# A change to a kernel

A Trainium2 kernel in raw Bass. Each change is traced through the code before it is run; then its result is given, and at the end why.

## The inputs

From the reference program:

~~~python
D_MODEL = 1024
BATCH = 1
SEQ = 256
DEPTH = 2
D_FF = 2816
FFN_HALF = 0.5
DN_HEAD_DIM = 128
DN_HEADS = D_MODEL // 128
DN_WIDTH = DN_HEADS * DN_HEAD_DIM
DN_CONV = 4
DN_CHUNK = 64
SB_HEAD_DIM = 128
SB_HEADS = D_MODEL // 128
SB_WIDTH = SB_HEADS * SB_HEAD_DIM
SB_BLOCK = 128
IN_SIZES = (3 * DN_WIDTH, DN_WIDTH, DN_HEADS, DN_HEADS, SB_WIDTH, SB_WIDTH, SB_WIDTH, D_MODEL, D_MODEL)
N_IN = 4 * DN_WIDTH + 2 * DN_HEADS + 3 * SB_WIDTH + 2 * D_MODEL
RMS_EPS = 1e-6
L2_EPS = 1e-6
GRID_W = 64
Q_BLOCK = 128
ROPE_THETA = 10000.0
EPS = 1e-6
MLA_HEADS = 6
MLA_NOPE = 64
MLA_ROPE = 32
MLA_V = 64
MLA_Q_RANK = 256
MLA_KV_RANK = 128
GQA_HEADS = 6
GQA_KV_HEADS = 2
GQA_DIM = 64
GMLP_GROUPS = 4
GMLP_DIM = 64
GMLP_CHUNK = 128
W_A = MLA_HEADS * MLA_V
W_B = GQA_HEADS * GQA_DIM
W_C = GMLP_GROUPS * GMLP_DIM
D_MIX = W_A + W_B + W_C
IN_SPLITS = (MLA_Q_RANK, MLA_KV_RANK, MLA_ROPE, W_B, GQA_KV_HEADS * GQA_DIM, GQA_KV_HEADS * GQA_DIM, 2 * W_C)
D_IN = 1568
MEM_HEADS = 4
def setup_inputs(seed=0):
    out = dict(first_inputs(seed))
    for name, value in second_inputs(seed + 1).items():
        if name != "x":
            out[name + "_2"] = value
    return out
def setup_inputs(seed=0):
    import zlib
    import numpy as np
    out = dict(_drawn_inputs(seed))
    spreads = {}
    factors = {'mla_q_norm_2': 3.368,
     'gqa_q_norm_2': 4.169,
     'gqa_k_norm_2': 4.681,
     'gmlp_v_norm_2': 3.744,
     'gmlp_b_s_2': 4.189,
     'mem_x_norm_2': 8.0,
     'mem_kv_norm_2': 8.0,
     'ffn_conv_b_2': 8.0}
    for name, (base, spread) in spreads.items():
        noise = np.random.default_rng([zlib.crc32(name.encode()), seed]).standard_normal(out[name].shape)
        drawn = base * np.exp(spread * noise) if base else spread * noise
        out[name] = __import__('jax').numpy.asarray(drawn.astype(out[name].dtype))
    for name, factor in factors.items():
        out[name] = (out[name] * factor).astype(out[name].dtype)
    return out
~~~

## The kernel

This version passes the check below. Parts that the changes do not touch are left out, as marked.

~~~python
from contextlib import ExitStack
from itertools import chain
import numpy as np
import concourse.bass as bass
from concourse import mybir
F32 = mybir.dt.float32
F32R = mybir.dt.float32r
ALU = mybir.AluOpType
ACT = mybir.ActivationFunctionType
AX_X = mybir.AxisListType.X
P = 128
D = 1024
S = 256
ST = S // P
KB = D // P
# ... lines 16 to 19 left out
RING = 3
UNIT = 2048
# ... lines 22 to 24 left out
H = P // 2
# ... lines 26 to 35 left out
MLA_H, GQA_H = 6, 6
MLA_DK, NOPE, ROPE = 96, 64, 32
MIX2_UNITS = 9 + 4 + 4 + 2 + 2
LAYER2_TURNS = (MIX2_UNITS + FFN_UNITS) // RING
# ... lines 40 to 49 stand in the diff
    _w += CONST_W.get(_name, 128)
CONST_TOTAL = _w
def constants():
    c = np.zeros((P, CONST_TOTAL), np.float32)
    def put(name, value):
        at, w = CONST_AT[name]
        c[:value.shape[0], at:at + value.shape[1]] = value
# ... lines 57 to 61 left out
    rot = np.zeros((P, P), np.float32)
    rot[np.arange(1, P, 2), np.arange(0, P, 2)] = -1.0
    rot[np.arange(0, P, 2), np.arange(1, P, 2)] = 1.0
    put("rot", rot)
    put("chunk", ((j // CHUNK == i // CHUNK) & (j <= i)).astype(np.float32))
    put("half", np.tile(np.eye(H, dtype=np.float32), (2, 1)))
# ... lines 68 to 71 left out
    before = (j < i).astype(np.float32)
# ... lines 73 to 75 left out
    def table(d_rot):
        t = np.arange(S, dtype=np.float32)
        row, col = np.floor(t / 64), t % 64
        n = d_rot // 4
        inv = (np.float32(10000.0) ** (-np.arange(n, dtype=np.float32) / np.float32(n))).astype(np.float32)
        ang = np.concatenate([row[:, None] * inv, col[:, None] * inv], axis=-1).astype(np.float32)
        return np.repeat(np.cos(ang), 2, axis=1).T.astype(np.float32), np.repeat(np.sin(ang), 2, axis=1).T.astype(np.float32)
# ... lines 83 to 88 stand in the diff
    put("scan", np.broadcast_to((np.arange(S) % CHUNK != 0).astype(np.float32), (P, S)))
    return c
class Steps:
    def __init__(self, names):
        self.names = list(names)
        assert len(set(self.names)) == len(self.names)
        self.count = len(self.names)
    def at(self, stage, name):
        return self.count * stage + (self.names.index(name) + 1)
class Own:
    def __init__(self, eng, sem):
        self.eng, self.sem, self.n = eng, sem, 0
    def restart(self):
        self.eng.sem_clear(self.sem)
        self.n = 0
    def link(self, ins):
        self.n += 1
        ins.then_inc(self.sem, 1)
        self.eng.wait_ge(self.sem, self.n)
# ... lines 108 to 111 left out
DELTA_PE = Steps(["turned"] + sum([[f"p{i}"] + (["eg"] if i == 2 else []) + [f"q{i}"] for i in range(LEVELS)], [])
                 + ["uw", "kv0", "ws1", "o", "osum"])
DELTA_ACT = Steps(["blocks", "uw", "query", "osq", "ors"])
DELTA_DVE = Steps(sum([[f"p{i}", f"y{i}"] + ([f"x{i}"] if i + 1 < LEVELS else []) for i in range(LEVELS)], [])
                  + ["qdec", "s0", "v1", "osq"])
PRE_ACT = Steps(["sq", "rs"])
SB_PE = Steps(["z", "tri", "pv"])
SB_ACT = Steps(["soft", "w", "o"])
SB_DVE = Steps(["nsp", "ex", "o"])
ROWS_ACT = Steps(["ln", "eg", "high"])
ROWS_DVE = Steps(["y", "g", "beg", "low", "cols"])
ROW_LOW = 32
def scores_order(n):
# ... lines 125 to 135 stand in the diff
ME_ORDER = [f"{kind}{b}" for kind in "stv" for b in range(ME_BATCHES)]
ME_PE = Steps(ME_ORDER)
ME_ACT = Steps([f"{kind}{b}" for kind in ("e", "pt", "oh") for b in range(ME_BATCHES)])
ME_DVE = Steps(["q0", "q1"] + [f"{kind}{b}" for kind in ("mx", "pn", "ol") for b in range(ME_BATCHES)])
# ... lines 140 to 178 left out
def mix1_unit(r):
    kind, c = MIX1_ORDER[r]
    n = 128 if kind in "ba" or (kind, int(c)) == ("gb", 3) else 256
    start = {"q": 0, "k": D, "v": 2 * D, "z": 3 * D, "b": B_COL, "a": A_COL, "sq": SB_COL, "sk": SB_COL + D,
             "sv": SB_COL + 2 * D, "ga": GA_COL, "gb": GB_COL, "wa": 0, "wb": 0, "wo": 0}[kind]
# ... lines 184 to 190 stand in the diff
def build_program(nc, a, const, out):
    ctx = ExitStack()
    with ctx:
        def sb(name, shape, dt=F32):
            return ctx.enter_context(nc.sbuf_tensor("sb_" + name, shape, dt))
        def sem(name):
            return ctx.enter_context(nc.semaphore(name))
        ps = ctx.enter_context(nc.psum_tensor("ps", [P, 8, 512], F32))
        raw = sb("raw", [P, RING, UNIT])
# ... lines 200 to 203 left out
        hT_h, hT_l = (hT_both[:, i] for i in range(2))
        o_h = sb("o_h", [P, KB, S], F32R)
        o_l = sb("o_l", [P, KB, S], F32R)
        qT = sb("qT", [P, KB, S])
        kT = sb("kT", [P, KB, S])
        vT = sb("vT", [P, KB, S])
        zT = sb("zT", [P, KB, S])
        tok = sb("tok", [P, ST, D])
        sq = sb("sq", [P, 2, 512])
        rs = sb("rs", [P, 2, 512])
        decay, attn, yinv = (sb(n, [P, 512]) for n in ("decay", "attn", "yinv"))
# ... lines 215 to 234 left out
        rstd = sb("rstd", [P, 8])
        row = sb("row", [P, S])
# ... lines 237 to 249 left out
        def cc(name):
            at, w = CONST_AT[name]
            return cst[:, at:at + w]
        def over(ap, n, axis=1):
            v = ap.unsqueeze(axis)
            shape = list(v.shape)
            shape[axis] = n
            return v.to_broadcast(shape)
        def halves(bank):
# ... lines 259 to 264 stand in the diff
        result = qT[:].rearrange("p (t k) n -> p t (k n)", t=ST)
        ident = cc("ident")
        cn_h, cn_l = hT_h[:, 0:3, :], hT_l[:, 0:3, :]
        gain_rows, gain_first = sb("gain_rows", [KB, P]), sb("gain_first", [P, KB])
        start_loaded, ident_loaded = sem("start_loaded"), sem("ident_loaded")
        gain_loaded, gain_turned, gain_ready = sem("gain_loaded"), sem("gain_turned"), sem("gain_ready")
        last_scaled, last_half = sem("last_scaled"), sem("last_half")
        x_loaded = [sem("x_loaded0"), sem("x_loaded1")]
# ... lines 273 to 278 stand in the diff
        rstd_ready, xn_ready, tr_ready, hh_ready, h_ready = (sem(n) for n in ("rstd_ready", "xn_ready", "tr_ready", "hh_ready", "h_ready"))
        x_ready = sem("x_ready")
        diag_ready, row_turned, row_ready = sem("diag_ready"), sem("row_turned"), sem("row_ready")
        exact_ready, exact_high, exact_low = sem("exact_ready"), sem("exact_high"), sem("exact_low")
        unit_scaled = sem("unit_scaled")
        half_done, memory_half, gate_scaled = sem("half_done"), sem("memory_half"), sem("gate_scaled")
        sil_ready, gate_used, up_used, act_ready = (sem(n) for n in ("sil_ready", "gate_used", "up_used", "act_ready"))
        bank_free = [sem("bank_free0"), sem("bank_free1")]
        rows_act, rows_dve, rows_pe = sem("rows_act"), sem("rows_dve"), sem("rows_pe")
        pre_pe, pre_act, pre_dve = sem("pre_pe"), sem("pre_act"), sem("pre_dve")
        fr_pe, fr_act, fr_dve = sem("front_pe"), sem("front_act"), sem("front_dve")
        out_done = sem("delta_out")
        dl_pe, dl_act, dl_dve = sem("delta_pe"), sem("delta_act"), sem("delta_dve")
        sb_pe, sb_act, sb_dve = sem("sb_pe"), sem("sb_act"), sem("sb_dve")
        gates_ready = sem("gates_ready")
        merged_ready = sem("merged_ready")
        m2_pe, m2_act, m2_dve = sem("m2_pe"), sem("m2_act"), sem("m2_dve")
        me_pe, me_act, me_dve = sem("me_pe"), sem("me_act"), sem("me_dve")
        mem_loaded, mem_rstd, mem_kv = sem("mem_loaded"), sem("mem_rstd"), sem("mem_kv")
        out_ready, out_stored = sem("out_ready"), sem("out_stored")
        act_own, dve_own = sem("act_own"), sem("dve_own")
# ... lines 300 to 314 left out
        def _(sp):
            def load(b, k, src, kk, n):
                slot = k % RING
                sp.wait_ge(lo_ready, RING * b + (k + 1))
                sp.sem_inc(loads_begun, 1)
                dst = raw[:, slot, 0:kk * n].rearrange("p (k n) -> p k n", k=kk)
                sp.dma_start(dst, src).then_inc(raw_loaded[slot], 16)
            def load_heads(b, k, src):
                slot = k % RING
                sp.wait_ge(lo_ready, RING * b + (k + 1))
                sp.sem_inc(loads_begun, 1)
                dst = raw[:, slot, 0:4 * 384].rearrange("p (k j h e) -> p k j h e", k=4, j=3, h=2)
                src = src.rearrange("o (k p) (h j e) -> p (o k) h j e", p=P, h=2, j=3)
                for h in range(2):
# ... lines 329 to 334 stand in the diff
                return of_layer(w, l)[:, bass.ds(r0, n), :].rearrange("o (k p) n -> p (o k) n", p=P)
            def ffn(w_in, w_out, l, b, between=None):
                gate = lambda k, c, bb=0: load(b + bb, k, cols(w_in, l, 256 * c, 256), 8, 256)
                up = lambda k, c, bb=0: load(b + bb, k, cols(w_in, l, DFF + 256 * c, 256), 8, 256)
# ... lines 339 to 345 left out
            def rest_of_constants():
                sp.dma_start(cst[:, 2 * P:CONST_TOTAL], const[:, 2 * P:CONST_TOTAL]).then_inc(start_loaded, 16)
            def next_vectors():
                sp.wait_ge(vec_taken, 1)
                layer1_vectors(sp, 1)
            x_rows = a["x"].rearrange("o (t p) d -> p (o t) d", p=P)
            for t in range(ST):
                sp.dma_start(x[:, t, :], x_rows[:, t, :]).then_inc(x_loaded[t], 16)
            sp.dma_start(cst[:, 0:2 * P], const[:, 0:2 * P]).then_inc(ident_loaded, 16)
            for l in range(DEPTH):
                b = LAYER1_TURNS * l
                ffn("ffn1_w_in", "ffn1_w_out", l, b, rest_of_constants if l == 0 else None)
                for r in range(MIX1_UNITS):
                    kind, _, c0, n = mix1_unit(r)
# ... lines 360 to 362 left out
            with sp.Fori(0, DEPTH) as l:
                sp.wait_ge(x_ready, updates(3 * l + (3 * DEPTH - 1)))
                sp.sem_inc(loads_begun, 1)
                sp.wait_ge(vec_taken, l + DEPTH)
                sp.wait_ge(zeroed, 1)
                sp.dma_start(memx, a["mem_2"].rearrange("o (t p) d -> p (o t) d", p=P)).then_inc(mem_loaded, 16)
                sp.dma_start(attn[:].rearrange("p (g q) -> p g q", g=4),
                             of_layer("gmlp_w_s_2", l).rearrange("o g p q -> p (o g) q")).then_inc(vec_loaded, 16)
                sp.dma_start(lmat[:, 0:S], of_layer("gmlp_v_norm_2", l).partition_broadcast(P).rearrange("p o n -> p (o n)")).then_inc(vec_loaded, 16)
                for at, name, n in ((V2_MIX, "mix_norm_2", 8), (V2_CQ, "mla_q_norm_2", 2), (V2_CKV, "mla_kv_norm_2", 1),
                                    (V2_ON, "out_norm_2", 8), (V2_MEMX, "mem_x_norm_2", 8), (V2_MEMKV, "mem_kv_norm_2", 8),
                                    (V2_FFN, "ffn_norm_2", 8), (V2_CB, "ffn_conv_b_2", 44)):
                    sp.dma_start(stage[at:at + n, 0, :], of_layer(name, l).rearrange("o (r n) -> (o r) n", n=P)).then_inc(vec_loaded, 16)
                for at, name in ((V2_GQ, "gqa_q_norm_2"), (V2_GK, "gqa_k_norm_2")):
                    for half in range(2):
                        sp.dma_start(stage[at:at + 1, 0, 64 * half:64 * half + 64], of_layer(name, l)).then_inc(vec_loaded, 16)
                sp.dma_start(stage[V2_BS:V2_BS + 4, 0, :], of_layer("gmlp_b_s_2", l).rearrange("o g p -> (o g) p")).then_inc(vec_loaded, 16)
                taps = of_layer("ffn_conv_w_2", l).rearrange("o j (r n) -> (o j) r n", n=P)
                for j in range(3):
# ... lines 382 to 388 stand in the diff
                        load(b, r, cols("w_in_2", l, c0, n), 8, n)
                load(b, 7, rows("mla_w_uq_2", l, 0, 256), 2, 576)
                load(b, 8, rows("mla_w_ukv_2", l, 0, 128), 1, 768)
                for m in range(4):
                    load(b, 9 + m, cols("mem_w_kv_2", l, 256 * m, 256), 8, 256)
# ... lines 394 to 400 left out
            sp.wait_ge(x_ready, updates(6 * DEPTH - 1))
            sp.dma_start(gain_row, a["final_norm_2"].partition_broadcast(P)).then_inc(start_loaded, 16)
            for t, c in ((0, slice(0, D)), (1, slice(D // 2, D))):
                sp.wait_ge(out_ready, t + 1)
                sp.dma_start(out.rearrange("o (t p) d -> p (o t) d", p=P)[:, t, c], result[:, t, c]).then_inc(out_stored, 16)
            sp.wait_ge(out_stored, 16 * (ST + 1))
        @block.gpsimd
        def _(pool):
            pool.sem_inc(lo_ready, RING)
            for u, width in enumerate(WIDTHS):
                if u == 0:
                    continue
                slot = u % RING
                pool.wait_ge(hi_ready, u + 1)
                if u < RING:
                    pool.wait_ge(lo_ready, RING + u)
# ... lines 417 to 422 left out
        def _(pe):
# ... lines 424 to 426 left out
            def weights(k, kk, n):
                slot = k % RING
                return [w[:, slot, 0:kk * n].rearrange("p (k n) -> p k n", k=kk) for w in (hi, lo)]
# ... lines 430 to 433 left out
            def product(dst, pairs, first=True, last=True):
                n = 0
                for (ah, al), (bh, bl) in pairs:
                    for s, m in ((ah, bh), (al, bh), (ah, bl)):
                        ins = mm(dst, s, m, start=first and n == 0, stop=last and n == 3 * len(pairs) - 1)
                        n += 1
                return ins
# ... lines 441 to 494 left out
            def unscaled_part(b, k, bank, q, k0, k1):
# ... lines 496 to 498 left out
                for t in range(ST):
                    tt_ = slice(t * P, (t + 1) * P)
# ... lines 501 to 636 left out
                def tile(buf, c, p):
                    i, t = probs[p]
                    return buf[:, 2 * c + i, t * P:(t + 1) * P]
# ... lines 640 to 752 left out
            def stick(l, c):
                g = NPAIR * l + c
                wa = lambda name: pe.wait_ge(sb_act, SB_ACT.at(g, name))
                wv = lambda name: pe.wait_ge(sb_dve, SB_DVE.at(g, name))
# ... lines 757 to 768 left out
                for i in range(2):
                    n0 = rsf[:, 384 * i:384 * i + S]
                    n1 = rsf[:, 384 * i + S:384 * (i + 1)]
# ... lines 772 to 860 left out
            def mixer2(l, b, q):
                wa = lambda name: pe.wait_ge(m2_act, M2_ACT.at(l, name))
                wv = lambda name: pe.wait_ge(m2_dve, M2_DVE.at(l, name))
                col = lambda v, k, c0, n: tuple(w[:, k, c0:c0 + n] for w in v)
# ... lines 865 to 874 left out
                pe.wait_ge(xn_ready, ST * 2 * l + ST)
                for g in range(2):
                    turn_memx(g)
                feature_part(b, 0, 0, q, 4, KB)
# ... lines 879 to 888 stand in the diff
                    arrived(b, u)
                    w = weights(u, 4, 384)
                    for j in range(3):
                        pairs = []
                        for c in range(4):
                            pairs.append((col(w, c, P * j, P), hb(4 * (u - 2) + c)))
# ... lines 895 to 906 stand in the diff
                wa("sq")
                flat = lambda v: v.rearrange("p k n -> p (k n)")
                mm(ps[:, 0, 0:S], cc("ones"), kT[:, 0, :], start=True, stop=False)
                mm(ps[:, 0, 0:S], cc("ones"), kT[:, 1, :], start=False, stop=True)
                mm(ps[:, 0, S:2 * S], cc("ones"), kT[:, 2, :], start=True, stop=True)
                mm(ps[:, 2, :], cc("halves"), flat(kT[:, 3:5, :]), start=True, stop=True)
                mm(ps[:, 3, :], cc("halves"), flat(kT[:, 5:7, :]), start=True, stop=True).then_inc(m2_pe, 1)
# ... lines 914 to 924 stand in the diff
                w = weights(7, 2, 576)
                QB, KBANK = (0, 1, 5), (4, 6, 7)
                for h in range(MLA_H):
# ... lines 928 to 934 stand in the diff
                    ins = product(ps[:, KBANK[h // 2], (h % 2) * S:(h % 2 + 1) * S], [(col(w, 0, P * h, P), (cn_h[:, 2, :], cn_l[:, 2, :]))])
                ins.then_inc(m2_pe, 1)
                wa("qa")
                for j in range(3):
# ... lines 939 to 944 stand in the diff
                    ins = product(ps[:, 2 + t, 0:384], [((cn_h[:, 2, tt_], cn_l[:, 2, tt_]), vals)])
                ins.then_inc(unit_done, 1)
                wa("kk")
                def turn_out(i):
# ... lines 949 to 970 left out
                def attention():
                    yield
                    for step in scores_order(M2_BATCHES):
                        kind, beta = step[0], int(step[1:])
                        bank = 2 * (beta % 2)
                        if kind == "s":
# ... lines 977 to 984 stand in the diff
                                    else:
                                        r = slice(64 * i, 64 * i + 64)
                                        left, right = qT[r, beta - 3, tt_], qT[r, 3, :]
                                    ins = mm(ps[:, bank + i, t * S:(t + 1) * S], left, right, start=True, stop=True)
                            ins.then_inc(m2_pe, 1)
                            if beta == 0:
                                wv("vn")
                                for t in range(ST):
                                    for g in range(4):
                                        c0 = t * S + g * 64
                                        ins = mm(ps[:, 6, c0:c0 + 64], plev[:, g * P:(g + 1) * P], yinv[:, c0:c0 + 64], start=True, stop=True)
                                ins.then_inc(m2_pe, 1)
                        elif kind == "t":
                            wa(f"e{beta}")
                            weights_out((sqf, rsf)[beta % 2], 4).then_inc(m2_pe, 1)
# ... lines 1000 to 1004 left out
                        else:
                            wa(f"pt{beta}")
                            buf = (qT[:, 4:8, :], zT[:, 0:4, :])[beta % 2]
                            for i in range(2):
                                for t in range(ST):
                                    dst = ps[:, bank, (i * ST + t) * 64:(i * ST + t + 1) * 64]
                                    for kt in range(ST):
                                        if beta < 3:
# ... lines 1013 to 1019 stand in the diff
                def mem_parts(r):
                    if r == 10:
                        wv("mix")
# ... lines 1023 to 1042 left out
            def memory(l, b, q):
                wa = lambda name: pe.wait_ge(me_act, ME_ACT.at(l, name))
                wv = lambda name: pe.wait_ge(me_dve, ME_DVE.at(l, name))
                n = 3 * l + (3 * DEPTH + 1)
                enter(3 * l + (3 * DEPTH + 1), n, q + 3, b, ((17, 6), (18, 7)), MEMORY_BANKS, MEMORY_ROW, 3, src=oT)
                for step in ME_ORDER:
# ... lines 1049 to 1063 left out
                    else:
                        wa(f"pt{beta}")
                        buf = (kT[:, 4:8, :], zT[:, 0:4, :])[beta % 2]
                        for i in range(2):
                            h = 2 * beta + i
                            for kt in range(ST):
                                val = mem_v[:, kt, h * P:(h + 1) * P]
                                ins = mm(ps[:, bank, i * S:(i + 1) * S], val, buf[:, i * ST + kt, :], start=kt == 0, stop=kt == ST - 1)
                        ins.then_inc(me_pe, 1)
                def out_part(m, t, c0, c1):
                    wh, wl = weights(19 + m, 4, 512)
                    tt_ = slice(t * P, (t + 1) * P)
# ... lines 1076 to 1101 left out
        def _(act):
# ... lines 1103 to 1105 left out
            def split(b, k, width=UNIT):
                slot = k % RING
# ... lines 1108 to 1419 left out
            def done(b, r):
                act.wait_ge(unit_done, RING * b + (r + RING + 1))
            def two_next(b, r):
                if r + 2 < MIX2_UNITS:
                    split(b, r + 2, MIX2_WIDTHS[r + 2])
            def mixer2(l, b, q):
                wp = lambda name: act.wait_ge(m2_pe, M2_PE.at(l, name))
# ... lines 1427 to 1436 stand in the diff
                fn(kT[:, 0:2, :], two(ps[:, 0, :]), ACT.Square)
# ... lines 1438 to 1454 stand in the diff
                e1 = eps_t[:, 0:1]
                fn(vT[:, 0, :], ps[:, 0, 0:S], ACT.Ln, bias=e1, scale=1.0 / 256)
                fn(vT[:, 1, :], ps[:, 0, S:2 * S], ACT.Ln, bias=e1, scale=1.0 / 128)
                own.link(fn(vT[:, 2:6, :], ps[:, 2:4, :].rearrange("p b (k n) -> p (b k) n", n=S), ACT.Ln, bias=e1, scale=1.0 / 64))
                sig(fn(vT[:, 0:6, :], vT[:, 0:6, :], ACT.Exp, scale=-0.5))
                wp("wst")
                sig(fn(plev[:], ps[:, 1, :], ACT.Copy))
                two_next(b, 6)
                done(b, 6)
                for dst, bank in ((xinv, 6), (yinv, 7)):
                    for t in range(ST):
                        ins = fn(dst[:, t * S:(t + 1) * S], ps[:, bank, t * S:(t + 1) * S], ACT.Gelu_apprx_tanh, scale=rstd[:, t:t + 1])
                sig(ins)
# ... lines 1468 to 1484 left out
                def mem_out(r):
# ... lines 1486 to 1488 left out
                    fn(dst, two(ps[:, 7 - m, :]), ACT.Copy).then_inc(mem_kv, 1)
                segs = ((0, 384), (384, 768), (768, D))
                spare = levels[:].rearrange("p (t k) n -> p t (k n)", t=ST)
                def segment(i):
                    c0, c1 = segs[i]
# ... lines 1494 to 1513 left out
            def attention(order, wp, wv, sig, scale, pts, bank, after, last=None):
                for step in order:
                    kind, beta = step[0], int(step[1:])
                    w = beta % 2
                    if kind == "s":
                        wv(f"mx{beta}")
                        pbuf = (sqf, rsf)[w]
                        for i in range(2 * ST):
                            ins = fn(pbuf[:, i * S:(i + 1) * S], ps[:, 2 * w + i // ST, (i % ST) * S:(i % ST + 1) * S], ACT.Exp,
                                     bias=negmax[:, w, i:i + 1], scale=scale(beta), accum_out=psum_p[:, w, i:i + 1])
# ... lines 1524 to 1532 left out
            def memory(l, b, n, q):
                wp = lambda name: act.wait_ge(me_pe, ME_PE.at(l, name))
                wv = lambda name: act.wait_ge(me_dve, ME_DVE.at(l, name))
                sig = lambda ins: ins.then_inc(me_act, 1)
# ... lines 1537 to 1548 left out
            def conv_ffn(l, b):
                F0, G0 = NCH * l + 2 * NCH * DEPTH, NCH * l
                def silu(j, dst):
                    act.wait_ge(gate_used, G0 + j + 1)
                    act.wait_ge(act_ready, F0 + j + 1)
                    fn(dst, decay[:].rearrange("p (k n) -> p k n", n=S), ACT.Silu).then_inc(sil_ready, 1)
# ... lines 1555 to 1572 left out
            for l in range(DEPTH):
                own.restart()
                b = LAYER2_TURNS * l + DEPTH * LAYER1_TURNS
                n, q = 3 * l + 3 * DEPTH, 5 * l + 3 * DEPTH
                split(b, 0)
                act.preload_act_table_set(LOGS)
                act.wait_ge(mem_loaded, 16 * l + 16)
# ... lines 1580 to 1585 stand in the diff
                    high_pair(q, g, gain2(V2_MIX), hT_h, AFTER_FFN_BANKS[g])
                act.wait_ge(heads_loaded[0], 80 * l + 80)
                two_next(b, 0)
                squares(n)
# ... lines 1590 to 1607 left out
            fn(result[:, 1, 0:D // 2], result[:, 1, 0:D // 2], ACT.Copy, scale=rstd[:, 1:2]).then_inc(last_half, 1)
# ... lines 1609 to 1611 left out
        def _(dve):
            own = Own(dve, dve_own)
            V = nc.vector
            tt, stt, ts = V.tensor_tensor, V.scalar_tensor_tensor, V.tensor_scalar
            def low_pair(q, g, gain, dst_h, dst_l, bank, at=0):
                dve.wait_ge(hh_ready, 4 * q + (g + 1))
                for i in range(2):
                    k = 2 * g + i
                    to = (k + at) % KB
# ... lines 1621 to 1623 left out
            def by_row(v):
                return tt(v, v, over(row[:], 2), ALU.mult)
# ... lines 1626 to 1894 left out
                own.link(V.tensor_tensor_scan(out=g_r[:, :], data0=cc("scan")[h8, :], data1=gates, initial=0.0, op0=ALU.mult, op1=ALU.add))
# ... lines 1896 to 1946 left out
            for l in range(DEPTH):
# ... lines 1948 to 1950 left out
                if l == 0:
                    dve.wait_ge(gain_turned, 1)
                    V.tensor_copy(gain_first[:, :], ps[:, 1, 0:KB]).then_inc(gain_ready, 1)
                    dve.wait_ge(gain_ready, 1)
                    for g in range(4):
# ... lines 1956 to 1958 left out
                        if g == 3:
                            ins.then_inc(lo_ready, 1)
# ... lines 1961 to 1976 left out
            def mixer2(l, b, q):
                wp = lambda name: dve.wait_ge(m2_pe, M2_PE.at(l, name))
                wa = lambda name: dve.wait_ge(m2_act, M2_ACT.at(l, name))
                me = lambda name: dve.wait_ge(m2_dve, M2_DVE.at(l, name))
                sig = lambda ins: ins.then_inc(m2_dve, 1)
                v2 = lambda c: vec2[:, c:c + 1]
                two = lambda v: v.rearrange("p (k n) -> p k n", n=S)
# ... lines 1984 to 2001 stand in the diff
                sig(ins)
                for k in range(3):
                    ins = stt(out=zT[:, k, :], in0=zT[:, k, :], scalar=v2(V2_CQ + k), in1=vT[:, (0, 0, 1)[k], :], op0=ALU.mult, op1=ALU.mult)
                own.link(ins)
                dve.wait_ge(unit_done, RING * b + (6 + RING + 1))
                sig(halve(cn_h, cn_l, zT[:, 0:3, :]))
# ... lines 2008 to 2023 stand in the diff
                sig(ins)
                h = slice(0, 96)
                turned = tok[h].rearrange("p t (k n) -> p (t k) n", n=S)[:, 0:6, :]
                def rope(k0, k1):
                    own.link(tt(kT[h, k0:k1, :], kT[h, k0:k1, :], over(cc("cosa")[h, :], k1 - k0), ALU.mult))
# ... lines 2029 to 2047 left out
                def seg(i, t):
                    c0, c1 = ((0, 384), (384, 768), (768, D))[i]
# ... lines 2050 to 2054 left out
                for beta in range(M2_BATCHES):
# ... lines 2056 to 2069 left out
                    for i in range(2):
                        c0 = 64 * (2 * beta + i) if beta < 3 else 384 + 64 * (beta - 3 + 3 * i)
# ... lines 2072 to 2091 left out
            def memory(l, b, n, q):
                wp = lambda name: dve.wait_ge(me_pe, ME_PE.at(l, name))
                wa = lambda name: dve.wait_ge(me_act, ME_ACT.at(l, name))
                sig = lambda ins: ins.then_inc(me_dve, 1)
# ... lines 2096 to 2125 left out
            def conv_ffn(l, b):
                F0, G0 = NCH * l + 2 * NCH * DEPTH, NCH * l
                def convolve(dst, src, blk):
                    for i in range(2):
                        c0 = i * S
                        ins = ts(dst[:, c0:c0 + S], src[:, i, :], vcol(V2_TAP[1], blk, i), vcol(V2_CB, blk, i), ALU.mult, ALU.add)
                    own.link(ins)
                    for i in range(2):
                        c0 = i * S
# ... lines 2135 to 2137 left out
                    for i in range(2):
                        c0 = i * S
# ... lines 2140 to 2208 left out
~~~

## The check

Each version is built for the chip and then run in the instruction-level simulator with its race detector on. The run must end, and the outputs must be finite and agree with the reference within bounds. A version can fail by a data race, a semaphore race, a deadlock, NaN or inf, wrong values, a read of memory that it has not written, or a refusal by the build. The simulator fills memory that was never written with NaN and refuses most reads of bytes that still belong to an earlier tile. The race detector takes semaphore waits and drains, with what follows from them, as order. Queue order serves between TensorE's matmuls and transposes, except in the row-tile case below; on another engine it does not order a compute instruction's write after an earlier compute instruction's read, whatever the distance. It also counts as data races, when nothing orders them, two engines on one PSUM bank and 32-partition quadrant, reads included; two matmuls from different row tiles of one tiling mode into one bank and quadrant; and two Pool instructions in which different Q7 cores both read or both write the same 16 partitions, the cores being counted from each operand's start partition. A wait on an engine's compute instruction covers its earlier compute instructions. Most reads of SBUF or PSUM bytes last written under another tensor's name are refused, padding included.

## Change 1, to the kernel above

~~~diff
--- before.py
+++ after.py
@@ -40,10 +40,12 @@
 V2_MIX, V2_CQ, V2_CKV, V2_GQ, V2_GK, V2_ON, V2_MEMX, V2_MEMKV, V2_FFN, V2_CB, V2_BS = 0, 8, 10, 11, 12, 13, 21, 29, 37, 45, 89
 V2_TAP = (128, 128 + 44, 256)
 V2_LOADS = 18
-W2_COLS = [(0, 256), (256, 160), (416, 384), (416, 384), (800, 256), (1056, 256), (1312, 256)]
+W2_COLS = [(0, 256), None, (416, 384), (416, 384), None, (1056, 256), (1312, 256)]
+W2_PIECES = {1: ((256, P), (800, P)), 4: ((928, P), (384, ROPE))}
+GV = P + ROPE
 CONSTS = ["ident", "ones", "halves", "tri", "rot", "chunk", "half", "inv0", "inv1", "inv2", "inv3", "inv4", "inv5",
-          "sbneg", "sbadd", "cosa", "sina", "cosb", "sinb", "scan"]
-CONST_W = {**{f"inv{n}": 64 for n in range(6)}, "half": 64, "sbneg": 384, "sbadd": 384, "cosa": 256, "sina": 256, "cosb": 256, "sinb": 256, "scan": 256}
+          "sbneg", "sbadd", "cosa", "sina", "cosb", "sinb", "cosk", "sink", "scan"]
+CONST_W = {**{f"inv{n}": 64 for n in range(6)}, "half": 64, "cosk": 64, "sink": 64, "sbneg": 384, "sbadd": 384, "cosa": 256, "sina": 256, "cosb": 256, "sinb": 256, "scan": 256}
 CONST_AT, _w = {}, 0
 for _name in CONSTS:
     CONST_AT[_name] = (_w, CONST_W.get(_name, 128))
@@ -83,6 +85,9 @@
     ca, sa = table(ROPE)
     put("cosa", np.concatenate([np.ones((NOPE, S), np.float32), ca]))
     put("sina", np.concatenate([np.zeros((NOPE, S), np.float32), sa]))
+    by_token = lambda v: v.T.reshape(ST, P, ROPE).transpose(1, 0, 2).reshape(P, ST * ROPE)
+    put("cosk", by_token(ca))
+    put("sink", by_token(sa * np.tile([-1.0, 1.0], ROPE // 2)[:, None]).astype(np.float32))
     cb, sbb = table(64)
     put("cosb", np.concatenate([cb, cb]))
     put("sinb", np.concatenate([sbb, sbb]))
@@ -125,11 +130,11 @@
     return ["s0", "s1", "t0", "v0"] + sum([[f"t{i}"] + ([f"s{i + 1}"] if i + 1 < n else []) + [f"v{i}"] for i in range(1, n)], [])
 M2_BATCHES = 6
 M2_SEG_AFTER = 3
-M2_PE = Steps(["sums", "wst", "rope", "kup", "qrope", "qrope2", "s0", "mix"] + scores_order(M2_BATCHES)[1:])
+M2_PE = Steps(["sums", "wst", "kturn", "rope", "kup", "qrope", "qrope2", "s0", "mix"] + scores_order(M2_BATCHES)[1:])
 M2_ACT = Steps(["sq", "gv", "rs", "wst", "gelu", "vrs", "qa", "kk", "kv", "e0"]
                + sum([[f"pt{b}"] + ([f"e{b + 1}"] if b + 1 < M2_BATCHES else []) + (["seg2", "seg0"] if b == M2_SEG_AFTER else [])
                       for b in range(M2_BATCHES)], []) + ["seg1"])
-M2_DVE = Steps(["gn", "cn", "gr", "kpe", "vn", "qr", "qr1", "qr2", "mx0", "mix"]
+M2_DVE = Steps(["kr", "kpe", "gn", "cn", "gr", "vn", "qr", "qr1", "qr2", "mx0", "mix"]
                + sum([([f"mx{b + 1}"] if b + 1 < M2_BATCHES else []) + (["segs"] if b == M2_SEG_AFTER + 1 else []) + [f"o{b}"]
                       for b in range(M2_BATCHES)], []))
 ME_BATCHES = 2
@@ -184,7 +189,7 @@
     return kind, c, start + int(256 * c), n
 def mix1_width(r):
     return KB * mix1_unit(r)[3] if r < MIX1_UNITS else UNIT
-MIX2_WIDTHS = [2048, 1280, 1536, 1536, 2048, 2048, 2048, 1152, 768] + [UNIT] * 12
+MIX2_WIDTHS = [2048, 2048, 1536, 1536, 1280, 2048, 2048, 1152, 768] + [UNIT] * 12
 FFN_WIDTHS = [UNIT] * FFN_UNITS
 WIDTHS = (DEPTH * (FFN_WIDTHS + [mix1_width(r) for r in range(MIX1_UNITS)] + FFN_WIDTHS)
           + DEPTH * (MIX2_WIDTHS + FFN_WIDTHS))
@@ -259,6 +264,7 @@
             return ps[:, bank:bank + 2, 0:S]
         def in_one(bank):
             return ps[:, bank, :].rearrange("p (k n) -> p k n", n=S)
+        key_rope = rs[:, 0, 0:ST * 96].rearrange("p (t n) -> p t n", t=ST)
         row_blocks = tuple(o[:, k, :] for o, k in ((o_h, 6), (o_h, 7)))
         row_parts = tuple(o[0:ROW_LOW + HEADS, :] for o in row_blocks)
         gain_row = vT[:, 0:4, :].rearrange("p k n -> p (k n)")
@@ -273,6 +279,7 @@
         loads_begun = sem("loads_begun")
         raw_loaded = [sem(f"raw_loaded{i}") for i in range(RING)]
         heads_loaded = [sem("heads_loaded0"), sem("heads_loaded1")]
+        pieces_loaded = sem("pieces_loaded")
         hi_ready, lo_ready, unit_done = sem("hi_ready"), sem("lo_ready"), sem("unit_done")
         vec_loaded, vec_taken, vec_ready = sem("vec_loaded"), sem("vec_taken"), sem("vec_ready")
         zeroed, eps_ready = sem("zeroed"), sem("eps_ready")
@@ -329,6 +336,14 @@
                     for j in range(3):
                         done = heads_loaded[k % 2] if h + j else raw_loaded[slot]
                         sp.dma_start(dst[:, :, j, h, :], src[:, :, h, j, :]).then_inc(done, 16)
+            def load_pieces(b, k, l):
+                slot = k % RING
+                sp.wait_ge(lo_ready, RING * b + (k + 1))
+                sp.sem_inc(loads_begun, 1)
+                (c0, n0), (c1, n1) = W2_PIECES[k]
+                dst = raw[:, slot, 0:KB * (n0 + n1)].rearrange("p (k n) -> p k n", k=KB)
+                sp.dma_start(dst[:, :, 0:n0], cols("w_in_2", l, c0, n0)).then_inc(raw_loaded[slot], 16)
+                sp.dma_start(dst[:, :, n0:n0 + n1], cols("w_in_2", l, c1, n1)).then_inc(pieces_loaded, 16)
             def cols(w, l, c0, n):
                 return of_layer(w, l)[:, :, bass.ds(c0, n)].rearrange("o (k p) n -> p (o k) n", p=P)
             def rows(w, l, r0, n):
@@ -382,7 +397,11 @@
                     dst = stage[44 * (j % 2):44 * (j % 2) + 44, 1 + j // 2, :]
                     sp.dma_start(dst, taps[j]).then_inc(vec_loaded, 16)
                 b = LAYER2_TURNS * l + DEPTH * LAYER1_TURNS
-                for r, (c0, n) in enumerate(W2_COLS):
+                for r in range(len(W2_COLS)):
+                    if r in W2_PIECES:
+                        load_pieces(b, r, l)
+                        continue
+                    c0, n = W2_COLS[r]
                     if r in (2, 3):
                         load_heads(b, r, of_layer("w_in_2", l)[:, 512 * (r - 2):512 * (r - 1), c0:c0 + n])
                     else:
@@ -879,10 +898,10 @@
                 for g in range(2, 4):
                     turn_memx(g)
                 arrived(b, 1)
-                w = weights(1, 8, 160)
+                w = weights(1, 8, 256)
                 hb = lambda c: (hT_h[:, c, :], hT_l[:, c, :])
                 product(ps[:, 1, 0:S], [(col(w, c, 0, P), hb(c)) for c in range(KB)])
-                product(ps[0:96, 1, S:2 * S], [(col(w, c, 64, 96), hb(c)) for c in range(KB)]).then_inc(unit_done, 1)
+                product(ps[:, 1, S:2 * S], [(col(w, c, P, P), hb(c)) for c in range(KB)]).then_inc(unit_done, 1)
                 pe.wait_ge(h_ready, 4 * q + 8)
                 turn_row(3 * l + 3 * DEPTH, MIX2_ROW)
                 for u in (2, 3):
@@ -895,12 +914,11 @@
                         ins = product(ps[:, 2 + j, 0:S], pairs, u == 2, u == 3)
                     ins.then_inc(unit_done, 1)
                 arrived(b, 4)
-                w = weights(4, 8, 256)
-                product(ps[:, 5, 0:S], [(col(w, c, 0, P), hb(c)) for c in range(KB)])
+                w = weights(4, 8, GV)
                 for t in range(ST):
                     tt_ = slice(t * P, (t + 1) * P)
-                    ins = product(ps[:, 5, S + t * P:S + (t + 1) * P],
-                                  [((hT_h[:, c, tt_], hT_l[:, c, tt_]), col(w, c, P, P)) for c in range(KB)])
+                    ins = product(ps[:, 5, t * GV:(t + 1) * GV],
+                                  [((hT_h[:, c, tt_], hT_l[:, c, tt_]), col(w, c, 0, GV)) for c in range(KB)])
                 ins.then_inc(unit_done, 1)
                 gmlp = lambda u: token_major(b, u, hT, lambda t: ps[:, u + 1, t * S:(t + 1) * S]).then_inc(unit_done, 1)
                 gmlp(5)
@@ -914,11 +932,14 @@
                 for g in range(4):
                     ins = nc.tensor.transpose(ps[:, 1, g * P:(g + 1) * P], attn[:, g * P:(g + 1) * P], ident)
                 ins.then_inc(m2_pe, 1)
+                wv("kr")
+                for t in range(ST):
+                    ins = nc.tensor.transpose(ps[0:96, 4, t * P:(t + 1) * P], key_rope[:, t, :], ident)
+                ins.then_inc(m2_pe, 1)
                 gmlp(6)
                 wv("gn")
                 mm(ps[:, 2, :], cc("rot"), flat(qT[:, 0:2, :]), start=True, stop=True)
-                mm(ps[:, 3, :], cc("rot"), flat(qT[:, 2:4, :]), start=True, stop=True)
-                mm(ps[0:96, 4, 0:S], cc("rot")[64:96, 0:96], zT[64:96, 3, :], start=True, stop=True).then_inc(m2_pe, 1)
+                mm(ps[:, 3, :], cc("rot"), flat(qT[:, 2:4, :]), start=True, stop=True).then_inc(m2_pe, 1)
                 wa("wst")
                 wv("cn")
                 arrived(b, 7)
@@ -928,7 +949,7 @@
                     ins = product(ps[0:96, QB[h // 2], (h % 2) * S:(h % 2 + 1) * S], [(col(w, c, 96 * h, 96), (cn_h[:, c, :], cn_l[:, c, :])) for c in range(2)])
                 ins.then_inc(unit_done, 1)
                 wa("gelu")
-                wv("gr")
+                wv("kpe")
                 arrived(b, 8)
                 w = weights(8, 1, 768)
                 for h in range(MLA_H):
@@ -939,6 +960,7 @@
                     ins = mm(ps[0:96, QB[j], :], cc("rot")[0:96, 0:96], flat(kT[0:96, 2 * j:2 * j + 2, :]), start=True, stop=True)
                     if j:
                         ins.then_inc(m2_pe, 1)
+                wv("gr")
                 for t in range(ST):
                     tt_ = slice(t * P, (t + 1) * P)
                     vals = tuple(v[:, 0, :].rearrange("p (h e) -> p h e", h=MLA_H)[:, :, NOPE:P] for v in w)
@@ -977,8 +999,8 @@
                             if beta == 0:
                                 wa("kv")
                             wv(("qr", "qr1")[beta] if beta < 2 else f"o{beta - 2}")
-                            for i in range(2):
-                                for t in range(ST):
+                            for t in range(ST):
+                                for i in range(2):
                                     tt_ = slice(t * P, (t + 1) * P)
                                     if beta < 3:
                                         left, right = kT[0:96, 2 * beta + i, tt_], vT[0:96, 2 * beta + i, :]
@@ -1013,7 +1035,7 @@
                                             c0 = kt * 384 + 64 * (2 * beta + i)
                                             val = flat(zT[:, 4:7, :])[:, c0:c0 + 64]
                                         else:
-                                            val = decay[:, kt * P + 64 * i:kt * P + 64 * i + 64]
+                                            val = decay[:, kt * GV + 64 * i:kt * GV + 64 * i + 64]
                                         ins = mm(dst, buf[:, i * ST + kt, t * P:(t + 1) * P], val, start=kt == 0, stop=kt == ST - 1)
                             ins.then_inc(m2_pe, 1)
                         yield
@@ -1427,10 +1449,11 @@
                 wv = lambda name: act.wait_ge(m2_dve, M2_DVE.at(l, name))
                 sig = lambda ins: ins.then_inc(m2_act, 1)
                 two = lambda v: v.rearrange("p (k n) -> p k n", n=S)
-                scaled = lambda i: act.wait_ge(unit_scaled, 4 * l + i)
+                scaled = lambda i: act.wait_ge(unit_scaled, 3 * l + i)
                 act.wait_ge(heads_loaded[1], 80 * l + 80)
                 two_next(b, 1)
                 take_row(3 * l + 3 * DEPTH, MIX2_ROW)
+                act.wait_ge(pieces_loaded, 32 * l + 32)
                 two_next(b, 2)
                 scaled(1)
                 fn(zT[:, 0:2, :], two(ps[:, 0, :]), ACT.Copy)
@@ -1438,17 +1461,16 @@
                 scaled(2)
                 fn(zT[:, 2, :], ps[:, 1, 0:S], ACT.Copy)
                 fn(kT[:, 2, :], ps[:, 1, 0:S], ACT.Square)
-                fn(zT[64:96, 3, :], ps[64:96, 1, S:2 * S], ACT.Copy)
+                fn(qT[:, 3, :], ps[:, 1, S:2 * S], ACT.Copy)
+                fn(kT[:, 6, :], ps[:, 1, S:2 * S], ACT.Square)
                 two_next(b, 3)
                 scaled(3)
                 fn(qT[:, 0:3, :], ps[:, 2:5, 0:S], ACT.Copy)
-                fn(kT[:, 3:6, :], ps[:, 2:5, 0:S], ACT.Square)
+                sig(fn(kT[:, 3:6, :], ps[:, 2:5, 0:S], ACT.Square))
                 two_next(b, 4)
-                scaled(4)
-                fn(qT[:, 3, :], ps[:, 5, 0:S], ACT.Copy)
-                sig(fn(kT[:, 6, :], ps[:, 5, 0:S], ACT.Square))
+                done(b, 4)
                 for t in range(ST):
-                    ins = fn(decay[:, t * P:(t + 1) * P], ps[:, 5, S + t * P:S + (t + 1) * P], ACT.Copy, scale=rstd[:, t:t + 1])
+                    ins = fn(decay[:, t * GV:(t + 1) * GV], ps[:, 5, t * GV:(t + 1) * GV], ACT.Copy, scale=rstd[:, t:t + 1])
                 sig(ins)
                 two_next(b, 5)
                 wp("sums")
@@ -1580,6 +1602,7 @@
                 for t in range(ST):
                     own.link(fn((sqf, rsf)[t], memx[:, t, :], ACT.Square, accum_out=ss[:, 6 + t:7 + t]))
                     rsqrt(rstd[:, 6 + t:7 + t], ss[:, 6 + t:7 + t], 1.0 / D).then_inc(mem_rstd, 1)
+                act.wait_ge(pieces_loaded, 32 * l + 16)
                 split(b, 1, MIX2_WIDTHS[1])
                 act.wait_ge(vec_ready, l + (DEPTH + 1))
                 for g in range(4):
@@ -1984,18 +2007,23 @@
                 for g in range(4):
                     low_pair(q + 1, g, gain2(V2_MEMKV), o_h, o_l, MEMX_BANKS[g])
                 dve.wait_ge(row_ready, 3 * l + (3 * DEPTH + 1))
-                for u in (0, 1, 3, 4):
+                for u in (0, 1, 3):
                     dve.wait_ge(unit_done, RING * b + (u + RING + 1))
-                    if u == 0:
-                        ins = by_row(in_one(0))
-                    elif u == 1:
-                        tt(ps[64:96, 1, S:2 * S], ps[64:96, 1, S:2 * S], row[64:96, :], ALU.mult)
-                        ins = tt(ps[:, 1, 0:S], ps[:, 1, 0:S], row[:], ALU.mult)
-                    elif u == 3:
+                    if u == 3:
                         ins = tt(ps[:, 2:5, 0:S], ps[:, 2:5, 0:S], over(row[:], 3), ALU.mult)
                     else:
-                        ins = tt(ps[:, 5, 0:S], ps[:, 5, 0:S], row[:], ALU.mult)
+                        ins = by_row(in_one(u))
                     ins.then_inc(unit_scaled, 1)
+                wa("gv")
+                r = slice(64, 96)
+                keys, cosk, sink = (v.rearrange("p (t n) -> p t n", t=ST) for v in (decay[:, 0:ST * GV], cc("cosk"), cc("sink")))
+                keys, swapped = keys[:, :, P:GV], rs[:, 1, 0:ST * ROPE].rearrange("p (t n) -> p t n", t=ST)
+                for to, of in ((0, 1), (1, 0)):
+                    tt(swapped[:, :, to::2], keys[:, :, of::2], sink[:, :, to::2], ALU.mult)
+                own.link(tt(key_rope[:, :, 64:96], keys, cosk, ALU.mult))
+                sig(tt(key_rope[:, :, 64:96], key_rope[:, :, 64:96], swapped, ALU.add))
+                wp("kturn")
+                sig(V.tensor_copy(vT[r, 0:6, :], over(ps[r, 4, 0:S], 6)))
                 wa("rs")
                 for j in range(4):
                     ins = stt(out=qT[:, j, :], in0=qT[:, j, :], scalar=v2(V2_GK if j == 3 else V2_GQ), in1=vT[:, 2 + j, :], op0=ALU.mult, op1=ALU.mult)
@@ -2008,16 +2036,10 @@
                 wp("rope")
                 me("gn")
                 wa("vrs")
-                r = slice(64, 96)
-                t1 = rs[r, 0, 0:S]
-                tt(t1, ps[r, 4, 0:S], cc("sina")[r, :], ALU.mult)
                 turned_g = (attn, mlev)
                 for i in range(2):
                     ins = tt(two(turned_g[i]), two(ps[:, 2 + i, :]), over(cc("sinb"), 2), ALU.mult)
                 sig(ins)
-                own.link(tt(zT[r, 3, :], zT[r, 3, :], cc("cosa")[r, :], ALU.mult))
-                own.link(tt(zT[r, 3, :], zT[r, 3, :], t1, ALU.add))
-                sig(V.tensor_copy(vT[r, 0:6, :], over(zT[r, 3, :], 6)))
                 for t in range(ST):
                     c = slice(t * S, (t + 1) * S)
                     ins = stt(out=yinv[:, c], in0=yinv[:, c], scalar=rstd[:, t:t + 1], in1=lmat[:, 0:S], op0=ALU.mult, op1=ALU.mult)
~~~

### Trace

1. Hunks in order.
- `W2_COLS`, `W2_PIECES`, `GV`: unit 1 becomes columns 256..383 plus 800..927; unit 4 becomes 928..1055 plus 384..415.
- `CONSTS`: `cosk` and `sink`, 64 wide, put by token with the sign folded in.
- `Steps`: PE gains "kturn"; DVE becomes "kr", "kpe", "gn", "cn", "gr", "vn".
- `MIX2_WIDTHS`: units 1 and 4 become 2048 and 1280.
- `key_rope`: a view of `rs[:, 0, 0:192]`.
- `pieces_loaded`, `load_pieces` and the SP loop.
- PE: units 1 and 4 in banks 1 and 5; "kturn" into bank 4; the old key rotation is removed; a wait on "kpe" is added and the one on "gr" moves; the score loops swap; `decay` gets stride `GV`.
- ACT: `scaled` counts 3 per layer; bank 1's second half goes to `qT[:, 3]` and `kT[:, 6]`; waits on pieces are added.
- DVE: three row scalings; the key rotation and "kpe" now stand before `wa("rs")`.

2. Columns. The splits start at 0, 256, 384, 416, 800, 928 and 1056. Unit 1 thus holds the latent and the GQA keys; unit 4 holds the GQA values and the rope key. Widths are 8*256 = 2048 and 8*160 = 1280, as listed. Correct.

3. Can a split of unit 1 or 4 run ahead of its second DMA? ACT waits `pieces_loaded, 32 * l + 16` directly before `split(b, 1, ...)`, and `32 * l + 32` before `two_next(b, 2)`, which splits unit 4. For l=0 these are 16 and 32; for l=1 they are 48 and 64. Could the two DMAs mix on the semaphore? Unit 4's load waits `lo_ready >= RING*b + 5`. With the initial RING of 3, that needs this layer's units 0 and 1 to be finished, hence ACT's first wait to have passed. The full increments stay apart, as the Trainium skill's DMA page demands of a shared semaphore.

4. `unit_scaled`: DVE increments for u = 0, 1, 3, and ACT waits 3l+1, 3l+2, 3l+3. The counts agree. At u=1 `by_row(in_one(1))` covers all 512 columns, and both products now write 128 partitions, so nothing is left unwritten.

5. PSUM bank 5: t=0 takes columns 0..159 and t=1 takes 160..319, inside one bank. ACT reads them after `done(b, 4)`, into `decay` columns 0..319 of 512. The later reader uses `kt * GV + 64 * i`, highest column 160+64+63 = 287, short of the rope key at 288. Consistent.

6. Is `kT[:, 6, :]` complete before the "sums" matmul reads it? It is squared from bank 1 before the `sig` on `kT[:, 3:6, :]`, which is "sq", and PE does `wa("sq")`. Bank 5 is not needed for the sums. Step order "sq", "gv" matches the two `sig` calls.

7. Does the transpose read unwritten columns 0..63 of `key_rope`? At the layer's start ACT writes `(sqf, rsf)[t]` from `memx[:, t, :]`, 1024 columns. The alias of `rsf` to `rs` is in a line left out; if it holds, these bytes are finite squares. DVE's `wa("gv")` is later on ACT, so DVE's writes come after them, and PE's `wv("kr")` follows. The transposed junk lands in partitions 0..63 of bank 4, which "kpe" does not read.

8. DVE arithmetic: two `tt` fill `swapped`, a third fills columns 64..95 and is linked. The wait on the third covers the earlier ones, so the add reads finished values. Even columns take odd keys times `-sin`, odd columns take even keys times `+sin`: the right rotation. Bank 4 before "kturn" was read by ACT up to "sq", and PE has waited; no conflict there.

9. Now the new place of "kpe". DVE runs:
`wp("kturn")`
`sig(V.tensor_copy(vT[r, 0:6, :], over(ps[r, 4, 0:S], 6)))`
`wa("rs")`
The destination is partitions 64..95 of `vT[:, 0:6, :]`. Who else owns those bytes then? ACT, after `wp("sums")`, writes `vT[:, 0, :]`, `vT[:, 1, :]` and `vT[:, 2:6, :]` with Ln, links, then runs `sig(fn(vT[:, 0:6, :], vT[:, 0:6, :], ACT.Exp, scale=-0.5))`, which is "rs". All 128 partitions are covered, so partitions 64..95 overlap exactly.

10. Is there any order between the two? DVE's waits before the copy are "gv" from ACT, signalled before ACT's `wp("sums")`, and "kturn" from PE. PE before "kturn" waits "sq" and then "kr"; the printed sequence is sums matmuls, four `attn` transposes, `wv("kr")`, two transposes. None of these follows "rs". In the other direction, ACT before the Ln and Exp waits "sums", which precedes "kturn" on PE and carries nothing from DVE's copy. ACT's next wait, `wp("wst")`, stands after "rs". So no path orders the Ln and Exp writes with the copy. The Trainium skill's overview says engines run in parallel and meet only through semaphores. This is a data race in both layers.

11. Would either order give right numbers? If the copy lands last, "gn" multiplies `qT[:, j]` by `vT[:, 2 + j, :]` and "cn" uses `vT[:, (0, 0, 1)[k], :]`; in partitions 64..95 these would be rotated keys instead of inverse norms. If Exp lands last, the rope rows of the MLA keys used as `vT[0:96, 2 * beta + i, :]` are inverse norms. Both are wrong. The removed code copied "kpe" after `me("gn")`, the "cn" `sig` and "gr", when those reads were over.

12. Remaining places. `wv("gr")` now stands before writes to `ps[:, 2 + t, 0:384]`, after DVE has read banks 2 and 3. The KBANK write to bank 4 follows `wv("kpe")`, which closes DVE's read. The wait chain gv, kr, kturn, kpe, then rs, gn, rope has no cycle: ACT reaches "rs" without DVE's "kr". The swapped score loops keep each product in its own columns and its own start and stop.

13. Weighing. The loads, columns, counts and rotation hold. The one fault is `vT[64:96, 0:6, :]`, written by DVE for "kpe" and by ACT for "rs" with no semaphore between them. The race exists on every schedule and comes before any output comparison; the wrong values of step 11 come second. The forecast is a data race on `vT` between ScalarE and VectorE.

Verdict before the run: it fails with a data race (chance of passing: 4 in 100).

### Result

The version failed with a data race.

~~~text
RaceCondition: Single-core race (core 0)
WRITE(sb_vT) without proper synchronization with prior op WRITE(sb_vT) which is Activation instruction #753, but this WRITE is only synchronized with Activation instructions through #751.
Prior Instruction I-16565 : ACT Activation wait:S[m2_pe]>=1 out=[dt.float32@sb_vT_set:[[2048, 128], [1, 256]]] in=[dt.float32@ps_set:[[4096, 128], [1, 256]], dt.float32@sb_eps_set:[[2, 128], [1, 1]], 0.00390625, 0] func=ActivationFunctionType.Ln 
Current Instruction I-19075 : DVE TensorCopy wait:S[m2_pe]>=3 out=[dt.float32@sb_vT_set+131072:[[2048, 32], [1, 1536]]] in=[dt.float32@ps_set+264192:[[4096, 32], [0, 6], [1, 256]]]  update:S[m2_dve]++1
~~~

## Trying a fix

Steps 9 to 11 found this: DVE's copy to `sb_vT_set+131072` after `m2_pe>=3` against ACT's Ln #753 after `m2_pe>=1`, DVE being ordered only through #751. The copy must follow "rs" and the norms' last reads; the link before "cn" closes both, so it moves behind "cn".

~~~diff
--- before.py
+++ after.py
@@ -135,5 +135,5 @@
                + sum([[f"pt{b}"] + ([f"e{b + 1}"] if b + 1 < M2_BATCHES else []) + (["seg2", "seg0"] if b == M2_SEG_AFTER else [])
                       for b in range(M2_BATCHES)], []) + ["seg1"])
-M2_DVE = Steps(["kr", "kpe", "gn", "cn", "gr", "vn", "qr", "qr1", "qr2", "mx0", "mix"]
+M2_DVE = Steps(["kr", "gn", "cn", "kpe", "gr", "vn", "qr", "qr1", "qr2", "mx0", "mix"]
                + sum([([f"mx{b + 1}"] if b + 1 < M2_BATCHES else []) + (["segs"] if b == M2_SEG_AFTER + 1 else []) + [f"o{b}"]
                       for b in range(M2_BATCHES)], []))
@@ -2023,6 +2023,4 @@
                 own.link(tt(key_rope[:, :, 64:96], keys, cosk, ALU.mult))
                 sig(tt(key_rope[:, :, 64:96], key_rope[:, :, 64:96], swapped, ALU.add))
-                wp("kturn")
-                sig(V.tensor_copy(vT[r, 0:6, :], over(ps[r, 4, 0:S], 6)))
                 wa("rs")
                 for j in range(4):
@@ -2034,4 +2032,6 @@
                 dve.wait_ge(unit_done, RING * b + (6 + RING + 1))
                 sig(halve(cn_h, cn_l, zT[:, 0:3, :]))
+                wp("kturn")
+                sig(V.tensor_copy(vT[r, 0:6, :], over(ps[r, 4, 0:S], 6)))
                 wp("rope")
                 me("gn")
~~~

After `wa("rs")` and `own.link(ins)` the Ln and Exp writes and all norm reads of `vT` are over. The step list moves with the signal, so counts agree. PE reaches "kturn", "rope" and unit 7 without "kpe", so no cycle arises, and `wv("kpe")` still guards bank 4. The remaining risk is a hidden fault in the left-out users of `rs`, `vT` or `decay`; it looks small. Chance of passing: 85 in 100.

The patched version passed the check.

The run confirms the repair as a whole, in the simulator's schedule, since the patched version was not run on a chip. It cures the fault: one copy and its step name move, and the bytes of `vT` are then free. It gives up the early "kpe", which now also waits for unit 6 through the `unit_done` wait before "cn"; a place directly after `own.link(ins)` would have met the need. No other printed place calls for the same mend.

## Why change 1 failed

The rule is that two engines' writes to the same bytes need a semaphore path between them, and a write must also follow earlier reads. Before the change `wa("rs")` gave the first for the "kpe" copy, and `me("gn")` and the `own.link(ins)` before "cn" gave the second.

A chip would be harmed: the Trainium skill's overview page says engines run in parallel and order only through semaphores, and here either final writer spoils the other's values (not run).

The trace in hindsight. The forecast was right. Steps 9 and 10 decided it, naming both writers and the missing order. The detector stopped at the first Ln, one of the writes that step 9 lists. Recounted: 2048 and 1280 widths, pieces at 16/32 and 48/64, three `unit_scaled` steps, highest `decay` column 287, all hold. Step 7 rested on a left-out line for the `rsf` alias; the patched version keeps `key_rope` in `rs`, and its run raised no complaint there.

To carry over. When a write is moved ahead of a wait on another engine, list every other writer and reader of its destination bytes and check that the waits still in front of it cover each access that must come first, since the removed wait may have protected a shared scratch buffer.
